# A change to a kernel

A Trainium2 kernel in Tile. Each change is traced through the code before it is run; then its result is given, and at the end why.

## The inputs

From the reference program:

~~~python
D_MODEL = 1024
BATCH = 1
SEQ = 2048
DEPTH = 1
CHUNK = 64
N_META = 16
N_MIXERS = 4
NORM_EPS = 1e-6
S5_GROUP = 16
S5_GROUPS = D_MODEL // S5_GROUP
S5_STATE = 64
S5_DT_MIN = 1e-3
S5_DT_MAX = 1e-1
RG_WIDTH = (4 * D_MODEL // 3) // 64 * 64
RG_BLOCKS = 16
RG_BLOCK = RG_WIDTH // RG_BLOCKS
RG_CONV = 4
RG_C = 8.0
SB_HEADS = 16
SB_HEAD_DIM = D_MODEL // SB_HEADS
SB_QBLOCK = 128
HG_HEADS = 8
HG_HEAD_DIM = D_MODEL // HG_HEADS
HG_BLOCK = math.gcd(CHUNK, N_META)
D_FF = (8 * D_MODEL // 3 + 127) // 128 * 128
FFN_CONV = 3
kernel_name = 'hybrid_streaming_encoder'
_first_inputs = setup_inputs
_narrow_inputs = setup_inputs
~~~

The reference program's inputs, by name, type and shape:

~~~text
x: float32 [1, 2048, 1024]
meta_tokens: float32 [16, 1024]
norm_mix: float32 [1, 1024]
norm_ffn: float32 [1, 1024]
s5_w_in: float32 [1, 1024, 1024]
s5_lam_re: float32 [1, 64, 64]
s5_lam_im: float32 [1, 64, 64]
s5_log_dt: float32 [1, 64]
s5_b_re: float32 [1, 64, 64, 16]
s5_b_im: float32 [1, 64, 64, 16]
s5_c_re: float32 [1, 64, 16, 64]
s5_c_im: float32 [1, 64, 16, 64]
s5_d: float32 [1, 1024]
s5_w_glu: float32 [1, 1024, 2048]
rg_w_in: float32 [0, 1024, 2688]
rg_conv_w: float32 [0, 4, 1344]
rg_conv_b: float32 [0, 1344]
rg_w_a: float32 [0, 16, 84, 84]
rg_b_a: float32 [0, 1344]
rg_w_i: float32 [0, 16, 84, 84]
rg_b_i: float32 [0, 1344]
rg_lambda: float32 [0, 1344]
rg_w_out: float32 [0, 1344, 1024]
sb_w_qkv: float32 [0, 1024, 3072]
sb_q_norm: float32 [0, 64]
sb_k_norm: float32 [0, 64]
sb_w_out: float32 [0, 1024, 1024]
hg_w_in: float32 [0, 1024, 4096]
hg_gamma: float32 [1, 1024]
hg_o_norm: float32 [0, 1024]
hg_w_out: float32 [0, 1024, 1024]
ffn_w_up: float32 [1, 1024, 5632]
ffn_conv_w: float32 [1, 3, 5632]
ffn_conv_b: float32 [1, 5632]
ffn_w_down: float32 [1, 2816, 1024]
~~~

## The kernel

This version passes the check below.

~~~python
import itertools
import math
from contextlib import ExitStack
import concourse.bass as bass
import concourse.tile as tile
from concourse import mybir
from concourse.masks import make_identity
from concourse._compat import with_exitstack
F16 = mybir.dt.float16
F32 = mybir.dt.float32
AF = mybir.ActivationFunctionType
ALU = mybir.AluOpType
P = 128
D = 1024
DK = 8
T = 16
NCB = 8
G = 8
FF = 2816
NF = 22
EPS = 1e-6
WS = 16.0
YS = 0.25
GS = 64.0
AS = 1.0 / 16.0
def _split(v, bits):
    m, e = math.frexp(v)
    return math.ldexp(math.floor(m * 2.0 ** bits), e - bits)
TWO_PI = 2.0 * math.pi
CW1 = _split(TWO_PI, 10)
CW2 = _split(TWO_PI - CW1, 10)
CW3 = TWO_PI - CW1 - CW2
RND = 1.5 * 2.0 ** 23
PI_IN = 3.1415925
@with_exitstack
def tile_kernel(ctx: ExitStack, tc: tile.TileContext, x, meta, norm_mix, norm_ffn, w_in, lam_re, lam_im, log_dt,
                b_re, b_im, c_re, c_im, d_skip, w_glu, w_up, conv_w, conv_b, w_down, out):
    nc = tc.nc
    V, A, PE, PO, SY = nc.vector, nc.scalar, nc.tensor, nc.gpsimd, nc.sync
    x3 = x[0].rearrange("(k t) d -> t k d", t=T)
    o3 = out[0].rearrange("(k t) d -> t k d", t=T)
    const = ctx.enter_context(tc.tile_pool(name="const", bufs=1))
    dram = ctx.enter_context(tc.tile_pool(name="dram", bufs=1, space=bass.MemoryType.DRAM))
    ident = const.tile([P, P], F32, name="ident")
    make_identity(nc, ident)
    mhalf = const.tile([P, 1], F32, name="mhalf")
    V.memset(mhalf, -0.5)
    gains = const.tile([P, 16], F32, name="gains")
    cwt = const.tile([P, 4, 44], F32, name="cwt")
    yd = dram.tile([T, P, D], F32, name="yd")
    ymd = dram.tile([P, 2, NCB], F32, name="ymd")
    h1d = dram.tile([T, P, D], F32, name="h1d")
    def rstd_of(pool, ss, n, nm):
        ms = pool.tile([P, 1], F32, tag="ms", bufs=4, name=f"ms{nm}")
        PO.tensor_scalar(ms[:n], ss[:n], 1.0 / D, EPS, op0=ALU.mult, op1=ALU.add)
        r = pool.tile([P, 1], F32, tag="rs", bufs=4, name=f"rs{nm}")
        PO.tensor_tensor(r[:n], ms[:n], mhalf[:n], op=ALU.pow)
        return r
    def mm3(ps, sh, sl, mh, ml, first, last):
        PE.matmul(out=ps, lhsT=sh, rhs=mh, start=first, stop=False)
        PE.matmul(out=ps, lhsT=sh, rhs=ml, start=False, stop=False)
        PE.matmul(out=ps, lhsT=sl, rhs=mh, start=False, stop=last)
    ctx.enter_context(tc.manual_schedule())
    psum = ctx.enter_context(tc.tile_pool(name="psum", bufs=2, space=bass.MemoryType.PSUM))
    cl = ctx.enter_context(ExitStack())
    big = cl.enter_context(tc.tile_pool(name="big", bufs=1))
    gl = cl.enter_context(tc.tile_pool(name="gl", bufs=1))
    wg, yT, gps, wg_eng = [], {}, {}, [PO]
    def alloc_wg():
        wg.extend(big.tile([P, DK, 2 * D], F16, tag=f"big{i}", name=f"wg{i}") for i in range(2))
    def split_wg(i, pool, tag, bufs):
        dk, hh = divmod(i, 2)
        cs_ = slice(D * hh, D * hh + D)
        st = pool.tile([P, D], F32, tag=tag, bufs=bufs, name=f"gst{dk}_{hh}")
        PO.dma_start(out=st, in_=w_glu[0, dk * P:(dk + 1) * P, cs_])
        yield
        if wg_eng[0] is V:
            A.activation(wg[0][:, dk, cs_], st, AF.Copy, scale=GS)
            V.scalar_tensor_tensor(wg[1][:, dk, cs_], st, GS, wg[0][:, dk, cs_], op0=ALU.mult, op1=ALU.subtract)
        else:
            A.activation(st, st, AF.Copy, scale=GS)
            A.copy(wg[0][:, dk, cs_], st)
            PO.tensor_tensor(wg[1][:, dk, cs_], st, wg[0][:, dk, cs_], op=ALU.subtract)
    yts = {}
    def load_y(t, tile_of, d0=0, d1=DK):
        yts[t] = tile_of("yt", [P, D], F32, f"yt{t}_{d0}")
        SY.dma_start(out=yts[t][:, 0:P * (d1 - d0)], in_=yd[t, :, P * d0:P * d1])
    def prep_y(t, tile_of, d0=0, d1=DK):
        w = P * (d1 - d0)
        if t not in yT:
            yT[t] = gl.tile([P, 2, DK, P], F16, tag="yT", bufs=2, name=f"yT_{t}")
        yt = yts.pop(t)
        yh = [tile_of("yh", [P, D], F16, f"yh{t}_{d0}_{i}") for i in range(2)]
        A.activation(yh[0][:, 0:w], yt[:, 0:w], AF.Copy, scale=YS)
        V.scalar_tensor_tensor(yh[1][:, 0:w], yt[:, 0:w], YS, yh[0][:, 0:w], op0=ALU.mult, op1=ALU.subtract)
        for i in range(2):
            SY.dma_start_transpose(out=yT[t][:, i, d0:d1], in_=yh[i][:, 0:w])
    def glu_mm(t, d0=0, d1=DK):
        if t not in gps:
            tags = ("u", "u", "v", "v") if t % 2 == 0 else ("t", "t", "y", "y")
            gps[t] = [psum.tile([P, 512], F32, tag=tags[i], name=f"g{t}_{i}") for i in range(4)]
        for dk in range(d0, d1):
            for (a, b) in ((0, 0), (0, 1), (1, 0)):
                for o in range(4):
                    PE.matmul(out=gps[t][o], lhsT=yT[t][:, a, dk], rhs=wg[b][:, dk, 512 * o:512 * o + 512],
                              start=(dk == 0 and a + b == 0), stop=(dk == DK - 1 and a == 1))
    with ExitStack() as c2:
        ld = c2.enter_context(tc.tile_pool(name="ld", bufs=2, side="right"))
        s5 = c2.enter_context(tc.tile_pool(name="s5", bufs=1, side="right"))
        hnT = [big.tile([P, DK, T, P], F16, tag=f"big{i}", name=f"hnT{i}") for i in range(2)]
        hmT = [big.tile([P, DK, T], F16, name=f"hmT{i}") for i in range(2)]
        hl = s5.tile([P, 2, 2, D], F16, tag="yf", name="hl")
        junk = s5.tile([P, D], F32, tag="Toep", name="junk")
        xslots = {}
        def load_x(r, eng):
            if r == T:
                xt = s5.tile([P, D], F32, tag="tmp", name="xm")
            elif r < 3 or r >= 13:
                tag, bufs = (("S", 2), ("S", 2), ("Z", 1))[r if r < 3 else r - 13]
                xt = s5.tile([P, D], F32, tag=tag, bufs=bufs, name=f"xt{r}")
            else:
                if r % 2:
                    tag, bufs = (("Win", 1), ("CA", 2), ("CA", 2), ("U", 2), ("U", 2))[(r - 3) // 2]
                    xslots[r // 2] = s5.tile([P, 2, D], F32, tag=tag, bufs=bufs, name=f"xs{r}")
                xt = xslots[(r - 1) // 2 if r % 2 == 0 else r // 2][:, 1 - r % 2]
            n = P if r < T else T
            eng.dma_start(out=xt[:n], in_=x3[T - 1 - r] if r < T else meta)
            return xt
        def norm_a(r, xt):
            n = P if r < T else T
            ss = ld.tile([P, 1], F32, tag="ss", bufs=4, name=f"ss{r}")
            A.activation(junk[:n], xt[:n], AF.Square, accum_out=ss[:n])
            return rstd_of(ld, ss, n, f"a{r}")
        def norm_b(r, xt, rs):
            n = P if r < T else T
            hi, lo = hl[:n, r % 2, 0], hl[:n, r % 2, 1]
            A.activation(hi, xt[:n], AF.Copy, scale=rs[:n])
            V.scalar_tensor_tensor(lo, xt[:n], rs[:n], hi, op0=ALU.mult, op1=ALU.subtract)
            for t, s in zip(hnT if r < T else hmT, (hi, lo)):
                SY.dma_start_transpose(out=t[:, :, r, :] if r < T else t, in_=s)
        NG = NCB * G
        pre = s5.tile([P, NG, T + 1], F32, name="pre")
        pim = s5.tile([P, NG, T + 1], F32, name="pim")
        coef = s5.tile([P, 4, NG], F32, name="coef")
        asc = s5.tile([P, 7, 2, 32], F32, name="asc")
        sgn = const.tile([P, 1], F32, name="sgn")
        eye = const.tile([P, T], F32, name="eye")
        ddg = s5.tile([P, NCB, T], F32, name="ddg")
        def setup_load():
            gst = ld.tile([16, P], F32, tag="gst", bufs=1, name="gst")
            SY.dma_start(out=gst[0:8], in_=norm_mix[0].rearrange("(a p) -> a p", p=P))
            SY.dma_start(out=gst[8:16], in_=norm_ffn[0].rearrange("(a p) -> a p", p=P))
            return gst
        def setup(gst):
            tg = psum.tile([P, 512], F32, tag="t", name="tg")
            PE.transpose(out=tg[:, 0:16], in_=gst, identity=ident[:16, :16])
            V.tensor_scalar(gains[:, 0:8], tg[:, 0:8], WS, None, op0=ALU.mult)
            V.tensor_copy(gains[:, 8:16], tg[:, 8:16])
        def zero_kd():
            zero = ld.tile([P, 7 * T], F32, tag="zero", bufs=1, name="zero")
            V.memset(zero, 0.0)
            for i in range(2):
                SY.dma_start(out=kd[i].rearrange("h g x -> (h g) x")[:, 0:7 * T], in_=zero)
        def params():
            V.memset(sgn[0:64], 1.0)
            V.memset(sgn[64:128], -1.0)
            lst = ld.tile([64, 2, 2, 64], F32, tag="lst", bufs=1, name="lst")
            for i, l in enumerate((lam_re, lam_im)):
                for c in range(2):
                    A.dma_start(out=lst[:, i, c], in_=l[0])
            ldt = ld.tile([64, 1], F32, tag="ldt", bufs=1, name="ldt")
            A.dma_start(out=ldt, in_=log_dt.rearrange("a g -> g a"))
            def tmp(nm):
                t = ld.tile([P, NG], F32, tag=f"q_{nm}", bufs=1, name=f"q_{nm}")
                return t
            ee, mag, n, s, hs, co, abm = (tmp(v) for v in ("ee", "mag", "n", "s", "hs", "co", "abm"))
            V.memset(ee, math.e)
            dt = ld.tile([64, 1], F32, tag="dt", bufs=1, name="dt")
            yield
            PO.tensor_tensor(dt, ee[:64, 0:1], ldt, op=ALU.pow)
            yield
            zst = ld.tile([64, 2, 2, 64], F32, tag="zst", bufs=1, name="zst")
            V.tensor_scalar(zst, lst, dt, None, op0=ALU.mult)
            yield
            lam = ld.tile([P, 4, NG], F32, tag="lam", bufs=1, name="lam")
            tl = psum.tile([P, 4, NG], F32, tag="t", name="tl")
            for j, src in enumerate((lst, zst)):
                for i in range(2):
                    PE.transpose(out=tl[:, 2 * j + i], in_=src[:, i].rearrange("g c p -> g (c p)"),
                                 identity=ident[:64, :64])
            V.tensor_copy(lam, tl)
            lr, li, z, an = (lam[:, i] for i in range(4))
            dcol = ld.tile([P, NCB], F32, tag="dcol", bufs=1, name="dcol")
            SY.dma_start(out=dcol, in_=d_skip[0].rearrange("(cb c) -> c cb", c=P))
            yield
            for i in range(16):
                PO.tensor_tensor(mag[:, 4 * i:4 * i + 4], ee[:, 4 * i:4 * i + 4], z[:, 4 * i:4 * i + 4], op=ALU.pow)
                if i % 2:
                    yield
            V.tensor_reduce(eye, ident.rearrange("p (g h) -> p h g", h=T), axis=mybir.AxisListType.X, op=ALU.add)
            V.tensor_scalar(n, an, 1.0 / TWO_PI, RND, op0=ALU.mult, op1=ALU.add)
            V.tensor_tensor(ddg, dcol.unsqueeze(2).to_broadcast([P, NCB, T]),
                            eye.unsqueeze(1).to_broadcast([P, NCB, T]), op=ALU.mult)
            V.tensor_scalar(n, n, -RND, None, op0=ALU.add)
            for cst in (CW1, CW2, CW3):
                V.scalar_tensor_tensor(an, n, -cst, an, op0=ALU.mult, op1=ALU.add)
            V.tensor_scalar(an, an, PI_IN, -PI_IN, op0=ALU.min, op1=ALU.max)
            yield
            A.activation(s, an, AF.Sin)
            A.activation(hs, an, AF.Sin, scale=0.5)
            den, t1, t2, cr, ci = (tmp(v) for v in ("den", "t1", "t2", "cr", "ci"))
            V.memset(pre[:, :, 0], 1.0)
            V.memset(pim[:, :, 0], 0.0)
            V.tensor_tensor(t1, lr, lr, op=ALU.mult)
            V.tensor_tensor(t2, li, li, op=ALU.mult)
            V.tensor_tensor(den, t1, t2, op=ALU.add)
            V.reciprocal(den, den)
            yield
            ar, ai = pre[:, :, 1], pim[:, :, 1]
            V.tensor_tensor(co, hs, hs, op=ALU.mult)
            V.tensor_scalar(co, co, -2.0, 1.0, op0=ALU.mult, op1=ALU.add)
            V.tensor_tensor(ai, mag, s, op=ALU.mult)
            V.tensor_tensor(ar, mag, co, op=ALU.mult)
            V.tensor_scalar(abm, ar, -1.0, None, op0=ALU.add)
            yield
            V.tensor_tensor(t1, abm, lr, op=ALU.mult)
            V.tensor_tensor(t2, ai, li, op=ALU.mult)
            V.tensor_tensor(s, ai, lr, op=ALU.mult)
            V.tensor_tensor(co, abm, li, op=ALU.mult)
            V.tensor_tensor(t1, t1, t2, op=ALU.add)
            V.tensor_tensor(s, s, co, op=ALU.subtract)
            V.tensor_tensor(cr, t1, den, op=ALU.mult)
            V.tensor_tensor(ci, s, den, op=ALU.mult)
            V.tensor_copy(coef[:, 0], cr)
            V.tensor_scalar(coef[:, 1], ci, sgn, -1.0, op0=ALU.mult, op1=ALU.mult)
            V.tensor_scalar(coef[:, 2], cr, sgn, -1.0, op0=ALU.mult, op1=ALU.mult)
            V.tensor_copy(coef[:, 3], ci)
            yield
            m = 1
            while m < T:
                a_ = slice(1, m + 1)
                b_ = slice(m + 1, 2 * m + 1)
                sh = [P, NG, m]
                cr_, ci_ = (t[:, :, m:m + 1].to_broadcast(sh) for t in (pre, pim))
                w = [s5.tile([P, 2, NG, 8], F32, tag="wit", bufs=2, name=f"pw{m}_{i}") for i in range(2)]
                w = [w[i // 2][:, i % 2] for i in range(4)]
                V.tensor_tensor(w[0][:, :, :m], pre[:, :, a_], cr_, op=ALU.mult)
                V.tensor_tensor(w[1][:, :, :m], pim[:, :, a_], ci_, op=ALU.mult)
                V.tensor_tensor(w[2][:, :, :m], pre[:, :, a_], ci_, op=ALU.mult)
                V.tensor_tensor(w[3][:, :, :m], pim[:, :, a_], cr_, op=ALU.mult)
                V.tensor_tensor(pre[:, :, b_], w[0][:, :, :m], w[1][:, :, :m], op=ALU.subtract)
                V.tensor_tensor(pim[:, :, b_], w[2][:, :, :m], w[3][:, :, :m], op=ALU.add)
                m *= 2
                yield
            ta = psum.tile([P, 512], F32, tag="t", name="ta")
            for i, t in enumerate((pre, pim)):
                for e in range(2):
                    PE.matmul(out=ta[64 * e:64 * e + 64, 32 * i:32 * i + 32], lhsT=ident[:, 0:64],
                              rhs=t.rearrange("p (q e) t -> p e q t", e=2)[:, e, :, T], start=True, stop=True)
            V.tensor_copy(asc[:, 0].rearrange("p a b -> p (a b)"), ta[:, 0:64])
            yield
            for l in range(6):
                r0, i0 = asc[:, l, 0], asc[:, l, 1]
                t3 = ld.tile([P, 32], F32, tag="t3", bufs=1, name=f"t3_{l}")
                t4 = ld.tile([P, 32], F32, tag="t4", bufs=1, name=f"t4_{l}")
                V.tensor_tensor(t3, r0, r0, op=ALU.mult)
                V.tensor_tensor(t4, i0, i0, op=ALU.mult)
                V.scalar_tensor_tensor(asc[:, l + 1, 1], r0, 2.0, i0, op0=ALU.mult, op1=ALU.mult)
                V.tensor_tensor(asc[:, l + 1, 0], t3, t4, op=ALU.subtract)
                if l % 2:
                    yield
        kd = [dram.tile([T, G, 23 * T], F32, name=f"kd{i}") for i in range(2)]
        ud = [dram.tile([T, P, P + 1], F32, name=f"ud{i}") for i in range(3)]
        wv = w_in[0].rearrange("(dk p) n -> p dk n", p=P)
        wt, U = {}, {}
        def load_win(cb):
            if 0 < cb < 3:
                st = s5.tile([P, DK, P], F32, tag="wit", bufs=2, name=f"wst{cb}")
            else:
                st = ld.tile([P, DK, P], F32, tag="wst", bufs=1, name=f"wst{cb}")
            SY.dma_start(out=st, in_=wv[:, :, cb * P:(cb + 1) * P])
            return st
        def split_win(cb, st):
            wp = ld.tile([P, 2, DK, 16, 8], F16, tag="win", bufs=3, name=f"win{cb}")
            ws = [wp[:, i] for i in range(2)]
            for dk in range(DK):
                src = st[:, dk].rearrange("p (g h) -> p h g", h=16)
                A.activation(ws[0][:, dk], src, AF.Copy, scale=gains[:, dk:dk + 1])
                V.scalar_tensor_tensor(ws[1][:, dk], src, gains[:, dk:dk + 1], ws[0][:, dk], op0=ALU.mult,
                                       op1=ALU.subtract)
                yield
            wt[cb] = [t.rearrange("p dk h g -> p dk (h g)") for t in ws]
        um = {}
        ump = {}
        def emit_u_meta(cbs):
            ps = psum.tile([P, len(cbs), T], F32, tag="t", name=f"um{cbs[0]}")
            for i, cb in enumerate(cbs):
                wh, wl = wt[cb]
                for dk in range(DK):
                    mm3(ps[:, i], wh[:, dk], wl[:, dk], hmT[0][:, dk], hmT[1][:, dk], dk == 0, dk == DK - 1)
                ump[cb] = ps[:, i]
        def evict_u_meta(cb):
            um[cb] = s5.tile([P, T], F32, tag="um", bufs=3, name=f"ums{cb}")
            A.activation(um[cb], ump.pop(cb)[:, ::-1], AF.Copy, scale=1.0 / WS)
        done = set()
        ups = {}
        utags = "uuyyv"
        def emit_u(cb, q, part=None, w=1, tag=0, dks=range(DK)):
            wh, wl = wt[cb]
            if (cb, q) not in ups:
                ups[cb, q] = psum.tile([P, 4, P], F32, tag=utags[tag], name=f"u{cb}_{q}")
            ps = ups[cb, q]
            r = slice(0, 4) if part is None else slice(part, part + w)
            rr = slice(4 * q + r.start, 4 * q + r.stop)
            for dk in dks:
                mm3(ps[:, r], wh[:, dk], wl[:, dk], hnT[0][:, dk, rr], hnT[1][:, dk, rr], dk == 0, dk == DK - 1)
        def evict_u(cb, q):
            if cb not in um:
                if cb not in ump:
                    emit_u_meta([cb])
                evict_u_meta(cb)
            tag = "us" if cb > 2 or len(done) > 11 else ("us", "us", "sta", "stb")[len(done) % 4]
            us = s5.tile([P, 4, P + 1], F32, tag=tag, bufs=2 if tag == "us" else 1, name=f"us{cb}_{q}")
            PO.tensor_copy(us[:, :, 0:1], um[cb][:, 4 * q:4 * q + 4].unsqueeze(2))
            A.activation(us[:, :, 1:P + 1], ups.pop((cb, q)), AF.Copy, scale=1.0 / WS)
            SY.dma_start(out=ud[cb % 3][4 * q:4 * q + 4].rearrange("r c k -> c r k"), in_=us)
            done.add((cb, q))
        def load_u(cb):
            U[cb] = s5.tile([P, 2, G, P + 1], F32, tag="U", bufs=2, name=f"U{cb}")
            for f in range(2):
                SY.dma_start(out=U[cb][:, f], in_=ud[cb % 3][8 * f:8 * f + 8].rearrange(
                    "r (h g) k -> (r h) g k", g=G))
        Win, CA, Toep, Bb, Z, S, WI, CS, KS = {}, {}, {}, {}, {}, {}, {}, {}, {}
        def load_bc(cb, eng=PO):
            gs = slice(G * cb, G * cb + G)
            xs = []
            for i in range(2):
                t = s5.tile([P, G, T], F32, tag=f"X{i}", name=f"X{i}_{cb}")
                for c, b in enumerate((b_re, b_im) if i == 0 else (b_im, b_re)):
                    eng.dma_start(out=t[64 * c:64 * c + 64], in_=b[0, gs].rearrange("g p h -> p g h"))
                xs.append(t)
            ct = s5.tile([P, 3, 64], F32, tag="ct", name=f"ct{cb}")
            for i, cc in enumerate((c_re, c_im, c_re)):
                eng.dma_start(out=ct[:, i], in_=cc[0, gs].rearrange("g h p -> (g h) p"))
            return xs, ct
        def gen_b(cb, xs):
            gs = slice(G * cb, G * cb + G)
            cf = [coef[:, i, gs].unsqueeze(2).to_broadcast([P, G, T]) for i in range(4)]
            bb = s5.tile([P, G + 1, T], F32, tag="bb", bufs=2, name=f"bb{cb}")
            bs = s5.tile([P, G, T], F32, tag="bs", name=f"bs{cb}")
            t1 = s5.tile([P, G, T], F32, tag="bt1", name=f"bt1_{cb}")
            t2 = s5.tile([P, G, T], F32, tag="bt2", name=f"bt2_{cb}")
            V.memset(bb[:, G], 0.0)
            V.tensor_tensor(t1, xs[0], cf[0], op=ALU.mult)
            V.tensor_tensor(t2, xs[1], cf[1], op=ALU.mult)
            yield
            V.tensor_tensor(bb[:, 0:G], t1, t2, op=ALU.add)
            yield
            V.tensor_tensor(t1, xs[1], cf[2], op=ALU.mult)
            V.tensor_tensor(t2, xs[0], cf[3], op=ALU.mult)
            yield
            V.tensor_tensor(bs, t1, t2, op=ALU.subtract)
            yield
            Bb[cb] = bb
            WI[cb] = []
            sh = [P, G, 8, T]
            for f in range(2):
                wit = s5.tile([P, G, 8, T], F32, tag="wit", bufs=2, name=f"wit{cb}_{f}")
                tm = s5.tile([P, G, 8, T], F32, tag="tmp", name=f"wtm{cb}_{f}")
                ts_ = slice(8 * f, 8 * f + 8)
                V.tensor_tensor(wit, pre[:, gs, ts_].unsqueeze(3).to_broadcast(sh),
                                bb[:, 0:G].unsqueeze(2).to_broadcast(sh), op=ALU.mult)
                yield
                V.tensor_tensor(tm, pim[:, gs, ts_].unsqueeze(3).to_broadcast(sh),
                                bs.unsqueeze(2).to_broadcast(sh), op=ALU.mult)
                yield
                V.tensor_tensor(wit, wit, tm, op=ALU.add)
                WI[cb].append(wit)
                yield
        def transp(cb):
            win = s5.tile([P, 2, G, P], F32, tag="Win", name=f"Win{cb}")
            for f in range(2):
                for gq in range(2):
                    pt = psum.tile([P, 4, P], F32, tag="t", name=f"wt{cb}_{f}_{gq}")
                    for i in range(4):
                        PE.transpose(out=pt[:, i], in_=WI[cb][f][:, 4 * gq + i].rearrange("p a b -> p (a b)"),
                                     identity=ident)
                    A.copy(win[:, f, 4 * gq:4 * gq + 4], pt)
            Win[cb] = win
        def transp_c(cb, ct):
            pc = psum.tile([P, 2, P], F32, tag="t", name=f"pc{cb}")
            for i in range(2):
                PE.transpose(out=pc[:, i], in_=ct[:, i:i + 2].rearrange("p a b -> p (a b)"), identity=ident)
            cs = s5.tile([P, 2, G, T], F32, tag="cs", name=f"cs{cb}")
            A.activation(cs[:, 0].rearrange("p a b -> p (a b)"), pc[:, 0], AF.Copy, scale=sgn)
            A.activation(cs[:, 1].rearrange("p a b -> p (a b)"), pc[:, 1], AF.Copy, scale=-1.0)
            CS[cb] = cs
        def gen_c(cb):
            cs = CS[cb]
            ca = s5.tile([P, G, T + 1, T], F32, tag="CA", bufs=2, name=f"CA{cb}")
            sh = [P, 4, T + 1, T]
            for gh in range(2):
                g4 = slice(4 * gh, 4 * gh + 4)
                gg = slice(G * cb + 4 * gh, G * cb + 4 * gh + 4)
                tm = s5.tile([P, 4, T + 1, T], F32, tag="tmp", name=f"ctm{cb}_{gh}")
                V.tensor_tensor(ca[:, g4], pre[:, gg].unsqueeze(3).to_broadcast(sh),
                                cs[:, 0, g4].unsqueeze(2).to_broadcast(sh), op=ALU.mult)
                yield
                V.tensor_tensor(tm, pim[:, gg].unsqueeze(3).to_broadcast(sh),
                                cs[:, 1, g4].unsqueeze(2).to_broadcast(sh), op=ALU.mult)
                yield
                V.tensor_tensor(ca[:, g4], ca[:, g4], tm, op=ALU.add)
                yield
            CA[cb] = ca
        def emit_k(cb):
            ca = CA[cb]
            kp = psum.tile([P, 2, 256], F32, tag="t", name=f"kp{cb}")
            bf = Bb[cb].rearrange("p g h -> p (g h)")
            for b in range(2):
                for i in range(4):
                    g = 4 * b + i
                    PE.matmul(out=kp[32 * i:32 * i + 32, b], lhsT=bf[:, 16 * g:16 * g + 32],
                              rhs=ca[:, g, 0:T].rearrange("p a b -> p (a b)"), start=True, stop=False)
                for i in range(4):
                    g = 4 * b + i
                    w = min(32, P - 16 * g)
                    PE.matmul(out=kp[32 * i:32 * i + w, b, 0:T], lhsT=ident[:, 16 * g:16 * g + w], rhs=ddg[:, cb],
                              start=False, stop=True)
            ks = s5.tile([P, 2, 256], F32, tag="ks", name=f"ks{cb}")
            A.copy(ks, kp)
            k_ = kd[cb % 2]
            for i in range(4):
                SY.dma_start(out=k_.rearrange("h (b i) x -> i h b x", i=4)[i, :, :, 7 * T:],
                             in_=ks[32 * i:32 * i + 16])
        def load_toep(cb):
            k_ = kd[cb % 2]
            tp = s5.tile([P, G, 256], F32, tag="Toep", name=f"Toep{cb}")
            for r in range(8):
                SY.dma_start(out=tp[16 * r:16 * r + 16], in_=k_[:, :, 16 * r:16 * r + 256])
            Toep[cb] = tp
        def emit_v(cb):
            s = s5.tile([P, 4, 2, P], F32, tag="S", bufs=2, name=f"S{cb}")
            for q2 in range(2):
                vp = psum.tile([P, 2, 2, P], F32, tag="v", name=f"vp{cb}_{q2}")
                for q in range(2):
                    for c in range(2):
                        for f in range(2):
                            for e in range(2):
                                g = 4 * q2 + 2 * q + e
                                PE.matmul(out=vp[64 * e:64 * e + 64, q, c],
                                          lhsT=Win[cb][:, f, g, 64 * c:64 * c + 64], rhs=U[cb][:, f, g, 0:P],
                                          start=(f == 0), stop=(f == 1))
                A.copy(s[:, 2 * q2:2 * q2 + 2].rearrange("p a b c -> p (a b c)"),
                       vp.rearrange("p a b c -> p (a b c)"))
            S[cb] = s
        def cstep(cb, l, dst, src, n, nm):
            s = S[cb]
            sh = [P, 4, 2, n]
            fr, fi = (asc[:, l, i, 4 * cb:4 * cb + 4].unsqueeze(2).unsqueeze(3).to_broadcast(sh) for i in range(2))
            ta = s5.tile([P, 4, 2, 64], F32, tag="sta", name=f"sta{nm}")
            tb = s5.tile([P, 4, 2, 64], F32, tag="stb", name=f"stb{nm}")
            V.tensor_tensor(ta[:, :, :, :n], s[:, :, :, src], fr, op=ALU.mult)
            V.tensor_tensor(tb[:, :, :, :n], s[:, :, :, src], fi, op=ALU.mult)
            yield
            V.tensor_tensor(s[:, :, :, dst], s[:, :, :, dst], ta[:, :, :, :n], op=ALU.add)
            yield
            V.tensor_tensor(s[:, :, 0, dst], s[:, :, 0, dst], tb[:, :, 1, :n], op=ALU.subtract)
            V.tensor_tensor(s[:, :, 1, dst], s[:, :, 1, dst], tb[:, :, 0, :n], op=ALU.add)
            yield
        def scan(cb):
            for l in range(3):
                st = 1 << l
                n = P // (2 * st)
                yield from cstep(cb, l, slice(2 * st - 1, P, 2 * st), slice(st - 1, P - st, 2 * st), n, f"{cb}u{l}")
            for k in range(4):
                dd = 1 << k
                n = 16 - dd
                yield from cstep(cb, 3 + k, slice(8 * dd + 7, P, 8), slice(7, P - 8 * dd, 8), n, f"{cb}k{k}")
            for l in (2, 1, 0):
                st = 1 << l
                n = P // (2 * st) - 1
                yield from cstep(cb, l, slice(3 * st - 1, P, 2 * st), slice(2 * st - 1, P - st, 2 * st), n,
                                 f"{cb}d{l}")
        def emit_z(cb):
            z = s5.tile([P, G, P], F32, tag="Z", name=f"Z{cb}")
            for c in range(2):
                for e in range(2):
                    SY.dma_start(out=z.rearrange("p (q e) k -> p e q k", e=2)[64 * c:64 * c + 64, e],
                                 in_=S[cb][64 * e:64 * e + 64, :, c])
            Z[cb] = z
        def emit_y(cb, mid=None):
            u, tp, ca, z = U[cb], Toep[cb], CA[cb], Z[cb]
            mp = psum.tile([P, 2], F32, tag="y", name=f"mp{cb}")
            for b in range(2):
                for f in range(2):
                    c0 = 224 if f == 0 else 96
                    for i in range(4):
                        g = 4 * b + i
                        PE.matmul(out=mp[32 * i:32 * i + 32, b:b + 1], lhsT=tp[:, g, c0:c0 + 32],
                                  rhs=u[:, 1 - f, g, 0:1], start=(f == 0), stop=(f == 1))
            mf = s5.tile([P, 2], F32, tag="mf", name=f"mf{cb}")
            A.activation(mf, mp, AF.Gelu_apprx_tanh)
            SY.dma_start(out=ymd[:, :, cb], in_=mf)
            yf = s5.tile([P, T, G, T], F32, tag="yf", name=f"yf{cb}")
            for gp in range(4):
                yp = psum.tile([P, 2, 256], F32, tag="y", name=f"yp{cb}_{gp}")
                for i in range(2):
                    g = 2 * gp + i
                    PE.matmul(out=yp[:, i], lhsT=u[:, 1, g, 1:P + 1], rhs=tp[:, g], start=True, stop=False)
                    PE.matmul(out=yp[:, i, P:256], lhsT=u[:, 0, g, 1:P + 1], rhs=tp[:, g, 0:P], start=False, stop=False)
                    PE.matmul(out=yp[:, i], lhsT=z[:, g], rhs=ca[:, g, 1:T + 1].rearrange("p a b -> p (a b)"),
                              start=False, stop=True)
                A.activation(yf[:, :, 2 * gp:2 * gp + 2].rearrange("p t g h -> p g t h"),
                             yp.rearrange("p g (t h) -> p g t h", h=T), AF.Gelu_apprx_tanh)
                if mid:
                    mid(gp)
            SY.dma_start(out=yd[0:T, :, cb * P:(cb + 1) * P].rearrange("t k c -> k t c"),
                         in_=yf.rearrange("p t g h -> p t (g h)"))
        def drive(*gens):
            gens = list(gens)
            while gens:
                for g in list(gens):
                    if next(g, 0) == 0:
                        gens.remove(g)
        cst = s5.tile([44, 4, P], F32, tag="ks", name="cst")
        def load_cst():
            for i in range(4):
                src = conv_w[0, i] if i < 3 else conv_b[0]
                SY.dma_start(out=cst[:, i], in_=src.rearrange("(a p) -> a p", p=P))
        par = params()
        seq = [0, 1, T] + list(range(2, T))
        xt, na = {}, {}
        xt[0] = load_x(0, SY)
        ws = {0: load_win(0)}
        gst = setup_load()
        next(par)
        for r in seq[1:3]:
            xt[r] = load_x(r, SY)
        ws[1] = load_win(1)
        xt[2] = load_x(2, SY)
        ws[2] = load_win(2)
        xt[3] = load_x(3, SY)
        next(par)
        na[0] = norm_a(0, xt[0])
        setup(gst)
        na[1] = norm_a(1, xt[1])
        plan = {0: "s", 1: "s", 2: "s", 3: "su", 5: ("h04", "h14", "h24"), 7: ("h06", "h16", "h26"), 8: ("e00", "e10"),
                9: ("e20",), 11: ("m022", "m123"), 12: ("e01", "e11", "e21", "m220"), 13: ("w",),
                14: (), 15: ("m031", "b", "e02", "e12", "e22", "e03", "l", "m132", "t", "m233", "x",
                              "p", "e13", "e23")}
        psteps = {**{i: 1 for i in range(0, 11)}, 11: 1, 12: 2, 13: 1, 14: 1, 15: 1, 16: 1}
        for i, r in enumerate(seq):
            if i + 2 < len(seq):
                r2 = seq[i + 2]
                na[r2] = norm_a(r2, xt[r2])
            norm_b(r, xt.pop(r), na.pop(r))
            if i + 5 < len(seq):
                xt[seq[i + 5]] = load_x(seq[i + 5], A)
            if i < 3:
                drive(split_win(i, ws.pop(i)))
            if r == 5:
                bc = load_bc(0, SY)
            if r == 6:
                zero_kd()
                load_cst()
            for _ in range(psteps.get(i, 0)):
                next(par, 0)
            for e in plan.get(r, ()):
                if e == "s":
                    for cb in range(min(3, r + 1)):
                        for part in range(r + 1) if r == cb else (r,):
                            emit_u(cb, 0, part=part, tag=cb)
                elif e == "u":
                    emit_u_meta([0, 1, 2])
                elif e[0] == "h":
                    for part in (int(e[2]) % 4,):
                        emit_u(int(e[1]), 1, part=part, w=2, tag=(3, 4, 0)[int(e[1])])
                elif e == "p":
                    drive(par)
                elif e == "b":
                    drive(gen_b(0, bc[0]))
                elif e == "t":
                    transp_c(0, bc[1])
                    transp(0)
                elif e == "w":
                    ws[3] = load_win(3)
                elif e == "x":
                    drive(split_win(3, ws.pop(3)))
                elif e == "l":
                    load_u(0)
                elif e[0] == "m":
                    emit_u(int(e[1]), int(e[2]), tag=int(e[3]))
                else:
                    evict_u(int(e[1]), int(e[2]))
        quads = [(cb, q) for cb in range(3, NCB) for q in range(4)]
        takes = [3, 3, 3, 3, 4, 4, 0, 0]
        wn = 4
        emit_v(0)
        tcv = psum.tile([P, 4, 44], F32, tag="t", name="tcv")
        for i in range(4):
            PE.transpose(out=tcv[:, i], in_=cst[:, i], identity=ident[:44, :44])
        V.tensor_scalar(cwt[:, 0:3], tcv[:, 0:3], 1.0 / GS, None, op0=ALU.mult)
        V.tensor_copy(cwt[:, 3], tcv[:, 3])
        bcn = load_bc(1)
        wgs = []
        NY = 6
        def s5_tile(kind, shape, dt, nm):
            if kind == "yt" and nm[2] == "0":
                return ld.tile(shape, dt, tag="wst", bufs=1, name=nm)
            tag, bufs = ("us", 2) if kind == "yh" else ("U", 2)
            return s5.tile(shape, dt, tag=tag, bufs=bufs, name=nm)
        def wg_load(i):
            wgs.append(split_wg(i, ld, "win", 3))
            next(wgs[i])
        def wg_split(i0, i1, eng=PO):
            for i in range(i0, i1):
                wg_eng[0] = eng
                next(wgs[i], 0)
                if i + 3 < 16:
                    wg_load(i + 3)
        for p in range(NCB - 1):
            take = quads[:takes[p]]
            quads = quads[takes[p]:]
            pen = p + 2 == NCB
            def uq(i, dks=range(DK)):
                if i < len(take):
                    emit_u(*take[i], dks=dks)
                    if DK - 1 in dks:
                        evict_u(*take[i])
            ct = bcn[1]
            if pen:
                alloc_wg()
                for i in range(3):
                    wg_load(i)
            fills = [gen_c(p), gen_b(p + 1, bcn[0])]
            if wn < NCB:
                fills.append(split_win(wn, load_win(wn)))
                wn += 1
            if p:
                emit_y(p - 1)
            fills = itertools.chain(*fills)
            for _ in range(4):
                next(fills)
            drive(fills, scan(p))
            transp_c(p + 1, ct)
            uq(0)
            load_u(p + 1)
            emit_k(p)
            uq(1)
            load_toep(p)
            emit_z(p)
            if pen:
                wg_split(0, 4)
                load_y(0, s5_tile, 0, NY)
                prep_y(0, s5_tile, 0, NY)
            transp(p + 1)
            uq(2, range(0, 4))
            emit_v(p + 1)
            if pen:
                wg_split(4, 6)
                glu_mm(0, 0, 3)
            else:
                bcn = load_bc(p + 2)
            uq(2, range(4, DK))
            uq(3)
        p = NCB - 1
        drive(gen_c(p))
        emit_k(p)
        emit_y(p - 1, lambda i: wg_split(6 + i, 7 + i))
        load_toep(p)
        drive(scan(p))
        emit_z(p)
        load_y(1, s5_tile, 0, NY)
        wg_split(10, 2 * NY)
        glu_mm(0, 3, NY)
        prep_y(1, s5_tile, 0, NY)
        wg_split(2 * NY, 16, V)
        emit_y(p)
    hn2 = ctx.enter_context(tc.tile_pool(name="hn2", bufs=1, side="right"))
    h2T = [hn2.tile([P, DK, T, P], F16, name=f"h2T{i}") for i in range(2)]
    m2T = hn2.tile([P, DK, 4], F16, name="m2T")
    fw = ctx.enter_context(tc.tile_pool(name="fw", bufs=2, side="right"))
    wseq = []
    for kb in range(2):
        wseq += [("u", f + NF * ab) for f in range(NF) for ab in range(2)]
        wseq += [("d", f) for r in range(2) for f in range(NF)]
    wst, whl = {}, {}
    def w_load(i):
        if i < len(wseq):
            kind, c = wseq[i]
            wst[i] = fw.tile([P, D], F32, tag="wst", name=f"fst{i}")
            if kind == "u":
                SY.dma_start(out=wst[i].rearrange("p (dk n) -> p dk n", n=P),
                             in_=w_up[0].rearrange("(dk p) n -> p dk n", p=P)[:, :, c * P:(c + 1) * P])
            else:
                SY.dma_start(out=wst[i], in_=w_down[0, c * P:(c + 1) * P])
    def w_split(i):
        if i < len(wseq):
            w_load(i + 1)
            st = wst.pop(i)
            t = fw.tile([P, 2, D], F16, tag="whl", bufs=3, name=f"fhl{i}")
            A.activation(t[:, 0], st, AF.Copy, scale=GS)
            V.scalar_tensor_tensor(t[:, 1], st, GS, t[:, 0], op0=ALU.mult, op1=ALU.subtract)
            whl[i] = t
    with ExitStack() as c3:
        gp = c3.enter_context(tc.tile_pool(name="gp", bufs=2, side="right"))
        x2 = {}
        def load_x2(t):
            if t < T:
                x2[t] = gp.tile([P, D], F32, tag="x2", name=f"x2_{t}")
                PO.dma_start(out=x2[t], in_=x3[t])
        def glu_post(t):
            pt, xt = gps.pop(t), x2.pop(t)
            sg = gp.tile([P, D], F32, tag="sg", bufs=1, name=f"sg{t}")
            h1 = gp.tile([P, D], F32, tag="h1", name=f"h1_{t}")
            ss = gp.tile([P, 1], F32, tag="ss", name=f"ss2_{t}")
            for o in range(2):
                cs_ = slice(512 * o, 512 * o + 512)
                A.activation(sg[:, cs_], pt[2 + o], AF.Sigmoid, scale=1.0 / (GS * YS))
                V.scalar_tensor_tensor(sg[:, cs_], pt[o], 1.0 / (GS * YS), sg[:, cs_], op0=ALU.mult, op1=ALU.mult)
                V.tensor_tensor(h1[:, cs_], sg[:, cs_], xt[:, cs_], op=ALU.add)
            SY.dma_start(out=h1d[t], in_=h1)
            A.activation(sg, h1, AF.Square, accum_out=ss)
            rs = rstd_of(gp, ss, P, f"b{t}")
            hn = gp.tile([P, D], F32, tag="hn", bufs=1, name=f"hn{t}")
            hl = gp.tile([P, 2, D], F16, tag="hl", name=f"hl{t}")
            V.scalar_tensor_tensor(hn, h1, rs, gfr, op0=ALU.mult, op1=ALU.mult)
            A.copy(hl[:, 0], hn)
            V.tensor_tensor(hl[:, 1], hn, hl[:, 0], op=ALU.subtract)
            for i in range(2):
                SY.dma_start_transpose(out=h2T[i][:, :, t, :], in_=hl[:, i])
        ytm, xm = (gp.tile(sh, F32, tag=nm, bufs=1, name=nm) for sh, nm in (([P, 2, DK], "ytm"), ([16, P], "xm")))
        def meta_load():
            for b in range(2):
                for tt in range(2):
                    SY.dma_start(out=ytm[64 * b:64 * b + 64, tt],
                                 in_=ymd.rearrange("(i t h) b cb -> b t i h cb", t=2, h=16)[b, tt])
            SY.dma_start(out=xm, in_=meta[14:16].rearrange("t (c p) -> (t c) p", p=P))
        def glu_meta():
            ym = gp.tile([P, DK, 2, 2], F16, tag="ym", bufs=1, name="ym")
            ytr = ytm.rearrange("p t c -> p c t")
            A.activation(ym[:, :, 0], ytr, AF.Copy, scale=YS)
            V.scalar_tensor_tensor(ym[:, :, 1], ytr, YS, ym[:, :, 0], op0=ALU.mult, op1=ALU.subtract)
            pm = psum.tile([P, 16, 4], F32, tag="u", name="gm")
            for o in range(16):
                for dk in range(DK):
                    PE.matmul(out=pm[:, o], lhsT=wg[0][:, dk, P * o:P * o + P],
                              rhs=ym[:, dk].rearrange("p a t -> p (a t)"), start=dk == 0, stop=False)
                for dk in range(DK):
                    PE.matmul(out=pm[:, o, 0:2], lhsT=wg[1][:, dk, P * o:P * o + P], rhs=ym[:, dk, 0], start=False,
                              stop=dk == DK - 1)
            px = psum.tile([P, 16], F32, tag="v", name="pxm")
            PE.transpose(out=px, in_=xm, identity=ident[:16, :16])
            gm = gp.tile([P, 16, 4], F32, tag="gms", bufs=1, name="gms")
            A.activation(gm, pm, AF.Copy, scale=1.0 / (GS * YS))
            gs = gp.tile([P, 16, 2], F32, tag="gss", bufs=1, name="gss")
            V.tensor_tensor(gs, gm[:, :, 0:2], gm[:, :, 2:4], op=ALU.add)
            hm = gp.tile([P, DK, 2], F32, tag="hm", bufs=1, name="hm")
            sq = gp.tile([P, DK, 2], F32, tag="sq", bufs=1, name="sqm")
            A.activation(sq, gs[:, 8:16], AF.Sigmoid)
            V.tensor_tensor(hm, gs[:, 0:8], sq, op=ALU.mult)
            V.tensor_tensor(hm, hm, px.rearrange("p (t c) -> p c t", t=2), op=ALU.add)
            V.tensor_tensor(sq, hm, hm, op=ALU.mult)
            sm = gp.tile([P, 2], F32, tag="sm", bufs=1, name="sm")
            V.tensor_reduce(sm, sq.rearrange("p c t -> p t c"), axis=mybir.AxisListType.X, op=ALU.add)
            one = gp.tile([P, P], F32, tag="sg", bufs=1, name="one")
            V.memset(one, 1.0)
            pr = psum.tile([P, 2], F32, tag="v", name="prm")
            PE.matmul(out=pr, lhsT=one, rhs=sm, start=True, stop=True)
            rm = gp.tile([P, 2], F32, tag="rm", bufs=1, name="rm")
            V.tensor_scalar(rm, pr, 1.0 / D, EPS, op0=ALU.mult, op1=ALU.add)
            PO.tensor_tensor(rm, rm, mhalf.to_broadcast([P, 2]), op=ALU.pow)
            V.tensor_tensor(hm, hm, rm.unsqueeze(1).to_broadcast([P, DK, 2]), op=ALU.mult)
            V.tensor_tensor(hm, hm, gains[:, 8:16].unsqueeze(2).to_broadcast([P, DK, 2]), op=ALU.mult)
            A.copy(m2T[:, :, 0:2], hm)
            V.tensor_tensor(m2T[:, :, 2:4], hm, m2T[:, :, 0:2], op=ALU.subtract)
        def gp_tile(kind, shape, dt, nm):
            return gp.tile(shape, dt, tag=kind, name=nm)
        gfr = gp.tile([P, D], F32, tag="gfr", bufs=1, name="gfr")
        PO.dma_start(out=gfr, in_=norm_ffn.to_broadcast([P, D]))
        for t in range(2):
            load_y(t, gp_tile, NY, DK)
        load_x2(0)
        load_x2(1)
        glu_mm(1, 0, NY)
        for t in range(2):
            prep_y(t, gp_tile, NY, DK)
        load_y(2, gp_tile)
        for t in range(2):
            glu_mm(t, NY, DK)
        prep_y(2, gp_tile)
        load_y(3, gp_tile)
        meta_load()
        glu_post(0)
        for t in range(1, T):
            if t + 1 < T:
                load_x2(t + 1)
                if t > 1:
                    prep_y(t + 1, gp_tile)
                    if t + 2 < T:
                        load_y(t + 2, gp_tile)
            glu_post(t)
            if t + 1 < T:
                glu_mm(t + 1)
            if t == 2:
                glu_meta()
            if t == T - 2:
                w_load(0)
                w_split(0)
    cl.close()
    fa = ctx.enter_context(tc.tile_pool(name="fa", bufs=1))
    fp = ctx.enter_context(tc.tile_pool(name="fp", bufs=2, side="right"))
    act = [fa.tile([P, NF, T, 64], F16, name=f"act{i}") for i in range(2)]
    halo = fa.tile([P, 44, 2], F32, name="halo")
    tagc = itertools.cycle("uuvvttyy")
    hus, pus = {}, {}
    def up_mm(kb, i, hf):
        kind, c = wseq[i]
        w = whl[i].rearrange("p a (dk n) -> p a dk n", n=P)
        pp = psum.tile([P, 8, 64], F32, tag=next(tagc), name=f"pu{i}_{hf}")
        js, ks_ = slice(8 * hf, 8 * hf + 8), slice(64 * kb, 64 * kb + 64)
        for dk in range(DK):
            mm3(pp, w[:, 0, dk], w[:, 1, dk], h2T[0][:, dk, js, ks_], h2T[1][:, dk, js, ks_], dk == 0, dk == DK - 1)
        pus[i, hf] = pp
    def up_halo(kb, i, hu):
        c = wseq[i][1]
        w = whl[i].rearrange("p a (dk n) -> p a dk n", n=P)
        pm = psum.tile([P, 4], F32, tag=next(tagc), name=f"pm{i}")
        for dk in range(DK):
            PE.matmul(out=pm, lhsT=w[:, 0, dk], rhs=m2T[:, dk], start=dk == 0, stop=False)
        for dk in range(DK):
            PE.matmul(out=pm[:, 0:2], lhsT=w[:, 1, dk], rhs=m2T[:, dk, 0:2], start=False, stop=dk == DK - 1)
        t4 = fp.tile([P, 4], F32, tag="t4", name=f"t4_{i}")
        A.copy(t4, pm)
        PO.tensor_tensor(hu[:, 0:2, 0], t4[:, 0:2], t4[:, 2:4], op=ALU.add)
    def up_conv(kb, i, hu):
        c = wseq[i][1]
        ab = c // NF
        y = fp.tile([P, T, 64], F32, tag=f"y{ab}", bufs=1, name=f"y{i}")
        for hf in range(2):
            o = slice(8 * hf, 8 * hf + 8)
            pp = pus.pop((i, hf))
            A.copy(hu[:, 2 + 8 * hf:10 + 8 * hf], pp)
            A.activation(y[:, o], pp, AF.Identity, bias=cwt[:, 3, c:c + 1], scale=cwt[:, 2, c:c + 1])
        A.copy(hu[:, 0:2, 1:64], hu[:, 16:18, 0:63])
        if kb == 0:
            PO.tensor_copy(halo[:, c], hu[:, 16:18, 63])
        V.scalar_tensor_tensor(y, hu[:, 1:17], cwt[:, 1, c:c + 1], y, op0=ALU.mult, op1=ALU.add)
        V.scalar_tensor_tensor(y, hu[:, 0:16], cwt[:, 0, c:c + 1], y, op0=ALU.mult, op1=ALU.add)
        if ab == 0:
            A.activation(y, y, AF.Silu)
        return y
    wi = 0
    for kb in range(2):
        late = []
        def up_act(f, ya, yb):
            V.scalar_tensor_tensor(yb, ya, AS, yb, op0=ALU.mult, op1=ALU.mult)
            A.copy(act[0][:, f], yb)
            V.tensor_tensor(act[1][:, f], yb, act[0][:, f], op=ALU.subtract)
        def up_rest(i):
            c = wseq[i][1]
            hu = fp.tile([P, 18, 64], F32, tag=f"hu{c // NF}", bufs=1, name=f"hu{i}")
            if kb == 0:
                up_halo(kb, i, hu)
            else:
                PO.tensor_copy(hu[:, 0:2, 0], halo[:, c])
            whl.pop(i)
            return up_conv(kb, i, hu)
        ys = []
        n0 = 0
        if kb == 0:
            n0 = 2
            for i in range(n0):
                if i:
                    w_split(i)
                up_mm(kb, i, 0)
        for n in range(2 * NF):
            i = wi + n
            if n + 1 >= n0:
                w_split(i + 1)
            for hf in range(n < n0, 2):
                up_mm(kb, i, hf)
            ys.append(up_rest(i))
            if n % 2:
                if n < 2 * NF - 1:
                    up_act(n // 2, *ys)
                else:
                    late = ys
                ys = []
        wi += 2 * NF
        for r in range(2):
            po = [psum.tile([P, 512], F32, tag="uuvvttyy"[i], name=f"po{kb}_{r}_{i}") for i in range(8)]
            hr = {}
            def load_hr(t4):
                j0 = 8 * r + 2 * t4
                hr[t4] = fp.tile([P, D], F32, tag="hr", bufs=4, name=f"hr{kb}_{r}_{t4}")
                for jj in range(2):
                    PO.dma_start(out=hr[t4][64 * jj:64 * jj + 64], in_=h1d[j0 + jj, 64 * kb:64 * kb + 64])
            for t4 in range(4):
                load_hr(t4)
            def down_mm(f, t4, n2):
                w = whl[wi + f]
                js = slice(8 * r + 2 * t4, 8 * r + 2 * t4 + 2)
                a0, a1 = (act[i][:, f, js].rearrange("p a b -> p (a b)") for i in range(2))
                cs_ = slice(512 * n2, 512 * n2 + 512)
                mm3(po[2 * t4 + n2], a0, a1, w[:, 0, cs_], w[:, 1, cs_], f == 0, f == NF - 1)
            for f in range(NF - 2):
                w_split(wi + f + 1)
                if f == 0 and late:
                    up_act(NF - 1, *late)
                    late = []
                for t4 in range(4):
                    for n2 in range(2):
                        down_mm(f, t4, n2)
                whl.pop(wi + f)
            w_split(wi + NF - 1)
            for t4 in range(4):
                for n2 in range(2):
                    for f in range(NF - 2, NF):
                        down_mm(f, t4, n2)
                if t4 == 0:
                    w_split(wi + NF)
            wi += NF
            for t4 in range(4):
                j0 = 8 * r + 2 * t4
                h = hr.pop(t4)
                for n2 in range(2):
                    cs_ = slice(512 * n2, 512 * n2 + 512)
                    V.scalar_tensor_tensor(h[:, cs_], po[2 * t4 + n2], 1.0 / (GS * AS), h[:, cs_], op0=ALU.mult,
                                           op1=ALU.add)
                for jj in range(2):
                    A.dma_start(out=o3[j0 + jj, 64 * kb:64 * kb + 64], in_=h[64 * jj:64 * jj + 64])
_INS = ['x', 'meta_tokens', 'norm_mix', 'norm_ffn', 's5_w_in', 's5_lam_re', 's5_lam_im', 's5_log_dt', 's5_b_re',
        's5_b_im', 's5_c_re', 's5_c_im', 's5_d', 's5_w_glu', 'ffn_w_up', 'ffn_conv_w', 'ffn_conv_b', 'ffn_w_down']
_OUTS = [((1, 2048, 1024), 'float32')]
def kernel(**inputs):
    import numpy as _np
    import concourse.bacc as _bacc
    import concourse.tile as _tile
    from concourse import mybir as _mybir
    from concourse.bass_utils import run_bass_kernel_spmd as _run
    nc = _bacc.Bacc("TRN2", target_bir_lowering=False, num_devices=1)
    arrays, args = {}, []
    for name in _INS:
        a = _np.ascontiguousarray(inputs[name])
        arrays[f"in_{name}_dram"] = a
        args.append(nc.dram_tensor(f"in_{name}_dram", a.shape, _mybir.dt.from_np(a.dtype), kind="ExternalInput").ap())
    for i, (shape, dtype) in enumerate(_OUTS):
        dt = _mybir.dt.from_np(_np.dtype(dtype))
        args.append(nc.dram_tensor(f"out_{i}_dram", shape, dt, kind="ExternalOutput").ap())
    with _tile.TileContext(nc) as tc:
        tile_kernel(tc, *args)
    r = _run(nc, [arrays], core_ids=[0])
    got = tuple(r.results[0][f"out_{i}_dram"] for i in range(len(_OUTS)))
    return got[0]
~~~

## The check

Each version is built for the chip and then run in the instruction-level simulator with its race detector on. The run must end, and the outputs must be finite and agree with the reference within bounds. A version can fail by a data race, a semaphore race, a deadlock, NaN or inf, wrong values, a read of memory that it has not written, or a refusal by the build. The simulator fills memory that was never written with NaN and refuses most reads of bytes that still belong to an earlier tile. Tile gives a tile its slot at its first write; tiles of one tag take their slots in the order in which the code first writes them, while other ready work may be reordered; a deadlock over slots is found when the kernel is built.

## Change 1, to the kernel above

~~~diff
--- before.py
+++ after.py
@@ -603,7 +603,7 @@
         V.tensor_copy(cwt[:, 3], tcv[:, 3])
         bcn = load_bc(1)
         wgs = []
-        NY = 6
+        NY = (5, 7)
         def s5_tile(kind, shape, dt, nm):
             if kind == "yt" and nm[2] == "0":
                 return ld.tile(shape, dt, tag="wst", bufs=1, name=nm)
@@ -632,12 +632,15 @@
                 alloc_wg()
                 for i in range(3):
                     wg_load(i)
+                load_y(0, s5_tile, 0, NY[0])
             fills = [gen_c(p), gen_b(p + 1, bcn[0])]
             if wn < NCB:
                 fills.append(split_win(wn, load_win(wn)))
                 wn += 1
             if p:
                 emit_y(p - 1)
+            if pen:
+                fills.append(prep_y(0, s5_tile, 0, NY[0]) for _ in range(1))
             fills = itertools.chain(*fills)
             for _ in range(4):
                 next(fills)
@@ -649,33 +652,32 @@
             uq(1)
             load_toep(p)
             emit_z(p)
-            if pen:
-                wg_split(0, 4)
-                load_y(0, s5_tile, 0, NY)
-                prep_y(0, s5_tile, 0, NY)
             transp(p + 1)
             uq(2, range(0, 4))
+            if pen:
+                wg_split(0, 2)
+                glu_mm(0, 0, 1)
             emit_v(p + 1)
-            if pen:
-                wg_split(4, 6)
-                glu_mm(0, 0, 3)
-            else:
+            if p + 2 < NCB:
                 bcn = load_bc(p + 2)
             uq(2, range(4, DK))
             uq(3)
         p = NCB - 1
         drive(gen_c(p))
+        wg_split(2, 4)
         emit_k(p)
-        emit_y(p - 1, lambda i: wg_split(6 + i, 7 + i))
+        glu_mm(0, 1, 2)
+        drive(scan(p))
+        emit_y(p - 1, lambda i: wg_split(4 + i, 5 + i))
         load_toep(p)
-        drive(scan(p))
         emit_z(p)
-        load_y(1, s5_tile, 0, NY)
-        wg_split(10, 2 * NY)
-        glu_mm(0, 3, NY)
-        prep_y(1, s5_tile, 0, NY)
-        wg_split(2 * NY, 16, V)
+        load_y(1, s5_tile, 0, NY[1])
+        wg_split(8, 10)
+        glu_mm(0, 2, NY[0])
         emit_y(p)
+        prep_y(1, s5_tile, 0, NY[1])
+        for i in range(10, 16):
+            wg_split(i, i + 1, V)
     hn2 = ctx.enter_context(tc.tile_pool(name="hn2", bufs=1, side="right"))
     h2T = [hn2.tile([P, DK, T, P], F16, name=f"h2T{i}") for i in range(2)]
     m2T = hn2.tile([P, DK, 4], F16, name="m2T")
@@ -779,15 +781,15 @@
         gfr = gp.tile([P, D], F32, tag="gfr", bufs=1, name="gfr")
         PO.dma_start(out=gfr, in_=norm_ffn.to_broadcast([P, D]))
         for t in range(2):
-            load_y(t, gp_tile, NY, DK)
+            load_y(t, gp_tile, NY[t], DK)
         load_x2(0)
         load_x2(1)
-        glu_mm(1, 0, NY)
+        glu_mm(1, 0, NY[1])
         for t in range(2):
-            prep_y(t, gp_tile, NY, DK)
+            prep_y(t, gp_tile, NY[t], DK)
         load_y(2, gp_tile)
         for t in range(2):
-            glu_mm(t, NY, DK)
+            glu_mm(t, NY[t], DK)
         prep_y(2, gp_tile)
         load_y(3, gp_tile)
         meta_load()
~~~

### Trace

1. The diff, hunk by hunk.
 - `NY = 6` becomes the tuple `(5, 7)`, a column split for each `t`.
 - Pass p=6 (`pen`): `load_y(0, s5_tile, 0, NY[0])` moves up behind the `wg_load` calls. It touches `ld` tag "wst" and reads `yd`.
 - Same pass: a generator expression that calls `prep_y(0, ...)` joins `fills`. It touches tag "us", `yT[0]` and the transposing DMAs on SY.
 - Same pass: the block with `wg_split(0, 4)`, `load_y` and `prep_y` behind `emit_z(p)` goes. `wg_split(0, 2)` and `glu_mm(0, 0, 1)` now stand before `emit_v(p + 1)`; `wg_split(4, 6)` and `glu_mm(0, 0, 3)` behind it go. PSUM tags "u" and "v" are touched.
 - Tail: `wg_split`, `glu_mm`, `scan(7)`, `emit_y(6)`, `load_y(1)` and `prep_y(1)` are reordered. Tags "U", "us", "win", "u" and "v" are touched.
 - GLU phase: `NY` becomes `NY[t]` or `NY[1]`.

2. Names. Every remaining use of `NY` in the printed code is indexed; the old `2 * NY` lines are removed. The generator expression yields the `None` that `prep_y` returns. `drive` tests `next(g, 0) == 0`, and `None` is not 0, so the chain goes on correctly. `for _ in range(4): next(fills)` takes four of the six yields of `gen_c(6)`, so `prep_y(0)` runs later, inside `drive(fills, scan(p))`, after its `load_y`. This closes.

3. Does `load_y(0, ..., 0, 5)` read columns of `yd` not yet written? It reads `yd[0, :, 0:640]`, blocks 0 to 4. Pass p calls `emit_y(p - 1)`, so passes 1 to 5 have emitted blocks 0 to 4 before pass 6. This closes. For `t=1` the load takes columns 0:896, blocks 0 to 6; `emit_y(p - 1)` with p=7 writes block 6 and stands before `load_y(1, ...)`. This closes too.

4. SBUF slots for the moved tiles.
 - "wst" has bufs=1. `wn` runs 4, 5, 6, 7 in passes 0 to 3, and those tiles are split there, so the slot is free in pass 6.
 - "us" has bufs=2. `takes` sums to 20 by pass 5, so no `evict_u` remains and `yh` finds both slots free.
 - "win" has bufs=3. All `emit_u` calls are done for the same reason, and `wg_split(i)` consumes tile i before it loads i+3.
 - "U" has bufs=2. `yt1_0` takes the slot of `U[6]`, whose last reader is `emit_y(6)`, written earlier.

5. Are the weights present for each `glu_mm`? Index i covers dk = i // 2. `wg_split(0, 2)` gives dk 0 for `glu_mm(0, 0, 1)`; `wg_split(2, 4)` gives dk 1 for `glu_mm(0, 1, 2)`; the `mid` calls give 4 to 7 and `wg_split(8, 10)` gives 8 and 9, so dk 2 to 4 for `glu_mm(0, 2, 5)`. The last loop gives 10 to 15 before the GLU phase. This closes.

6. PSUM tags. `psum` has bufs=2 and tags u, v, t and y, one bank for each slot, eight banks in all. On its first call `glu_mm(0, 0, 1)` finds no `gps[0]` and creates four tiles from `tags = ("u", "u", "v", "v") if t % 2 == 0`. The loop `for o in range(4)` writes all four with dk=0 on that call, so both "v" slots are taken at that point. Who still needs "v" afterwards?

7. The next call is `emit_v(p + 1)` with p=6, that is `emit_v(7)`. Its lines are `vp = psum.tile([P, 2, 2, P], F32, tag="v", name=f"vp{cb}_{q2}")` for q2 = 0 and 1. Before the change `emit_v(p + 1)` stood ahead of the first `glu_mm(0, ...)`, so `vp7_0` and `vp7_1` were evicted by `A.copy(s[...], vp...)` before `gps[0]` took the slots. Now `gps[0][2]` and `gps[0][3]` are first written before `vp7_0`, in code order, and tiles of one tag keep that order.

8. When are the two "v" slots freed again? `gps[0][2]` and `gps[0][3]` are written further by `glu_mm(0, 1, 2)`, `glu_mm(0, 2, 5)` and, in the GLU phase, `glu_mm(0, 5, 8)`. They are read by `A.activation(sg[:, cs_], pt[2 + o], AF.Sigmoid, ...)` in `glu_post(0)`. A release depends on all accessors, so neither slot is free before `glu_post(0)`.

9. Does `glu_post(0)` depend on `vp7_0`? `vp7_*` feeds `S[7]`, which `scan(7)` updates and `emit_z(7)` copies into `Z[7]`. `emit_y(7)` uses `Z[7]` and writes block 7 of `yd`. `load_y(0, gp_tile, 5, DK)` reads columns 640:1024, block 7 among them, and `prep_y(0, gp_tile, 5, DK)` turns that into `yT[0][:, :, 5:8]`. `glu_mm(0, 5, DK)` needs that, and `glu_post(0)` comes behind it. So `vp7_0` waits for a release that waits for `vp7_0`.

10. Could reordering escape the cycle? If `vp7_0` took a slot first there would be none, but slots of one tag are granted in the order of first writes in the code, and `glu_mm(0, 0, 1)` comes first. The kernel is also under `tc.manual_schedule()`, and the later matmuls of `gps[0]` stand behind `emit_v(7)` on TensorE, whose matmuls the Trainium skill's TensorE page says start and complete in program order. The cycle is also one of data alone, so no schedule breaks it.

11. Remaining places. Tag "u" has no user between `glu_mm(0, 0, 1)` and the GLU phase, since no `emit_u` is left. Tags "t" and "y" are free for `emit_k(7)` and `emit_y(6)`; `gps[1]` takes them only in the GLU phase. `scan(7)` ahead of `emit_y(6)` is harmless, as it uses `S[7]`, "sta" and "stb". The transposes of 640, 896, 384 and 128 columns are whole 128-blocks of 2-byte data in SBUF, issued from SY alone, so they meet the DMA page's size and dtype rules and its one-stream rule; the skill states no lower limit that the 128-wide one breaks.

12. Weighing. Data order, weights and SBUF slots close. The one fault is certain: `gps[0]` holds both "v" banks from before `emit_v(7)` until `glu_post(0)`, which needs the result of `emit_v(7)`. Such a wait over slots is found when the kernel is built, so the forecast is a deadlock.

Verdict before the run: it deadlocks (chance of passing: 3 in 100).

### Result

The version deadlocked.

~~~text
DeadlockException: Deadlock detected!
Tile vp7_0_4028 (needed by I-4029, InstMatmult from kernel.py::450) is waiting for a slot of tag 'v' of pool 'psum' (bufs=2); all of that tag's slots are held by g0_2_4013, g0_3_4014.
If the tiles on a line above must be live at the same time, raise bufs= for their tag or give some of them another tag.
  line 953, in kernel: with _tile.TileContext(nc) as tc:
~~~

## Trying a fix

Steps 6 to 9 found this fault: `vp7_0` waits for tag "v" of `psum`, whose two slots `g0_2` and `g0_3` hold. The repair must have `emit_v(7)` take and free both slots before `glu_mm(0, 0, 1)` creates `gps[0]`; swapping the calls does that.

~~~diff
--- before.py
+++ after.py
@@ -655,8 +655,8 @@
             transp(p + 1)
             uq(2, range(0, 4))
+            emit_v(p + 1)
             if pen:
                 wg_split(0, 2)
                 glu_mm(0, 0, 1)
-            emit_v(p + 1)
             if p + 2 < NCB:
                 bcn = load_bc(p + 2)
~~~

`vp7_0` and `vp7_1` are now written first and freed by their `A.copy`, so `g0_2` and `g0_3` follow them, and no later tile needs "v" before `glu_post(0)`. Slot counts stay the same, and `wg_split(0, 2)` still precedes its matmuls. The remaining risk comes from the change itself: the 128-column transpose for `t=1` into `yT[1][:, i, 7:8]`, and the moved tail. Both look sound, so a pass is likely. Chance of passing: 87 in 100.

The patched version passed the check.

The run confirms that with `emit_v(7)` written first the kernel builds and its outputs agree; the patched version was not run on a chip. The patch cures the fault. It gives up the place of `glu_mm(0, 0, 1)` ahead of `emit_v(7)`. The try's "The repair must have" is too strong: by the code, `vp7_0` and `vp7_1` could also go under tag "t", idle between `transp(7)` and `emit_k(7)`.

## Why change 1 failed

The deciding rule is the check's: a tile takes its slot at its first write, and tiles of one tag do so in code order. With it goes the release, which waits for all accessors of a tile. So a tile that the releases of all the slots' holders wait for has to be first written before at least one of those holders, or under a tag with a slot that is free or comes free without it.

Before the change `emit_v(p + 1)` stood ahead of the first `glu_mm(0, 0, 3)`, which protected these lines.

On a chip. The build stops while the instructions are being ordered, so no program exists and nothing reaches a chip.

The trace in hindsight. Steps 6 to 9 decided it, and they hold: the message confirms the tile, the tag, bufs=2 and the two holders.

The last sentence of step 10 is false: the cycle is not one of data alone. The wait of `vp7_0` for `gps[0]` is a wait over slots of tag "v", and only the path from `vp7_0` to `glu_post(0)` is data. The patched version leaves that data path as it was, changes only the order of the calls and with it that of the first writes, and passes.

Recounted: `takes` sums to 3+3+3+3+4+4 = 20, equal to five blocks of four quads; weight indices 0 to 9 cover dk 0 to 4, and 10 to 15 cover dk 5 to 7.

The pass of the patched version bears out, for the check, what steps 2 to 5 and 11 say of names, data order, weights, the other slots and the transposes, the 128-column one included. No second fault showed.

To carry over. When a long-lived tile, such as a PSUM accumulation, is first written earlier, list the later first writes under its tag up to its release; if every slot of the tag is held by a tile whose release waits for one of those later tiles, the build deadlocks.
